# A change to a kernel

A Trainium2 kernel in Tile for eight cores. Each change is traced through the code before it is run; then its result is given, and at the end why.

## The inputs

From the reference program:

~~~python
D_MODEL = 1024
BATCH = 1
SEQ = 512
DEPTH = 1
D_PLE = 256
N_ATTN_HEADS = 8
HEAD_DIM = 64
D_ATTN = N_ATTN_HEADS * HEAD_DIM
N_GMLP_GROUPS = 8
GMLP_GROUP_DIM = 64
D_GMLP = N_GMLP_GROUPS * GMLP_GROUP_DIM
D_MIX = D_ATTN + D_GMLP
D_IN_PROJ = 3 * D_ATTN + 2 * D_GMLP
D_FF = 4 * D_MODEL
MOBA_BLOCK = 256
MOBA_TOPK = 3
Q_CHUNK = 128
GMLP_CHUNK = 128
ROPE_THETA = 500000.0
ROPE_DIM = HEAD_DIM // 4
NORM_EPS = 1e-6
NEG_INF = -1e30
kernel_name = "hymba_moba_gmlp_hybrid_layer"
_drawn_inputs = setup_float32
def setup_float32(seed: int = 0) -> dict:
    key = jax.random.key(0)
    ks = jax.random.split(key, 20)
    f32 = jnp.float32
    def nrm(k, shape, scale):
        return jax.random.normal(k, shape, f32) * scale
    def gain(k, shape):
        return 1.0 + 0.05 * jax.random.normal(k, shape, f32)
    return {
        "x": jax.random.normal(ks[0], (BATCH, SEQ, D_MODEL), f32),
        "p": jax.random.normal(ks[1], (DEPTH, BATCH, SEQ, D_PLE), f32),
        "mix_pre_g": gain(ks[2], (DEPTH, D_MODEL)),
        "w_in": nrm(ks[3], (DEPTH, D_MODEL, D_IN_PROJ), D_MODEL ** -0.5),
        "gmlp_ln_g": gain(ks[4], (DEPTH, D_GMLP)),
        "gmlp_ln_b": nrm(ks[5], (DEPTH, D_GMLP), 0.02),
        "w_s": nrm(ks[6], (DEPTH, N_GMLP_GROUPS, GMLP_CHUNK, GMLP_CHUNK), GMLP_CHUNK ** -0.5),
        "b_s": 1.0 + 0.1 * jax.random.normal(ks[7], (DEPTH, N_GMLP_GROUPS, GMLP_CHUNK), f32),
        "attn_out_g": gain(ks[8], (DEPTH, D_ATTN)),
        "gmlp_out_g": gain(ks[9], (DEPTH, D_GMLP)),
        "w_o": nrm(ks[10], (DEPTH, D_MIX, D_MODEL), D_MIX ** -0.5),
        "mix_post_g": gain(ks[11], (DEPTH, D_MODEL)),
        "mlp_pre_g": gain(ks[12], (DEPTH, D_MODEL)),
        "w_up": nrm(ks[13], (DEPTH, D_MODEL, D_FF), D_MODEL ** -0.5),
        "w_down": nrm(ks[14], (DEPTH, D_FF, D_MODEL), D_FF ** -0.5),
        "mlp_post_g": gain(ks[15], (DEPTH, D_MODEL)),
        "w_ple": nrm(ks[16], (DEPTH, D_PLE, D_MODEL), D_PLE ** -0.5),
        "w_ple_gate": nrm(ks[17], (DEPTH, D_MODEL, D_MODEL), D_MODEL ** -0.5),
        "b_ple_gate": nrm(ks[18], (DEPTH, D_MODEL), 0.02),
        "ple_post_g": gain(ks[19], (DEPTH, D_MODEL)),
    }
def setup_float32(seed=0):
    import zlib
    import numpy as np
    out = dict(_drawn_inputs(seed))
    spreads = {}
    factors = {}
    for name, (base, spread) in spreads.items():
        noise = np.random.default_rng([zlib.crc32(name.encode()), seed]).standard_normal(out[name].shape)
        drawn = base * np.exp(spread * noise) if base else spread * noise
        out[name] = __import__('jax').numpy.asarray(drawn.astype(out[name].dtype))
    for name, factor in factors.items():
        out[name] = (out[name] * factor).astype(out[name].dtype)
    return out
def setup_inputs():
    return {k: jnp.asarray(v).astype(jnp.bfloat16) for k, v in setup_float32(0).items()}
~~~

## The kernel

This version passes the check below. Lines that stand in the diff are not repeated here, as marked.

~~~python
import numpy as np
import ml_dtypes
from concourse import mybir
import concourse.bass as bass
F32 = mybir.dt.float32
BF = mybir.dt.bfloat16
AF = mybir.ActivationFunctionType
ALU = mybir.AluOpType
AX = mybir.AxisListType
W8 = ("core_a", "core_b", "hbm")
G8 = [list(range(8))]
EPS = 1e-6
NEG = -1e30
def input_shard_spec():
    return {
        "gmlp_ln_g": (None, W8),
        "gmlp_ln_b": (None, W8),
        "w_s": (None, W8, None, None),
        "b_s": (None, W8, None),
        "w_up": (None, None, W8),
        "w_down": (None, W8, None),
    }
def _tables():
    pos = np.arange(512, dtype=np.float32)
    half = 8
    inv = np.float32(500000.0) ** (-np.arange(half, dtype=np.float32) / np.float32(half))
    ang = pos[:, None] * inv[None, :].astype(np.float32)
    cos, sin = np.cos(ang), np.sin(ang)
    c16 = np.concatenate([cos, cos], 1).reshape(4, 128, 16).transpose(1, 0, 2)
    s16 = np.concatenate([-sin, sin], 1).reshape(4, 128, 16).transpose(1, 0, 2)
    i = np.arange(128)
    quad = (i[:, None] % 32 == i[None, :] % 32).astype(np.float32)
    f32 = np.concatenate([c16.reshape(128, 64), s16.reshape(128, 64), quad], 1).astype(np.float32)
    ident = np.eye(128, dtype=np.float32)
    cmask = np.where(i[None, :] <= i[:, None], 0.0, NEG).astype(np.float32)
    tril_t = (i[:, None] <= i[None, :]).astype(np.float32)
    sel = np.zeros((128, 2, 32), np.float32)
    for r in range(8):
        for k in range(16):
            for m in range(2):
                sel[r * 16 + k, m, m * 16 + k] = 1
    ind = np.zeros((128, 2), np.float32)
    ind[:64, 0] = 1
    ind[64:, 1] = 1
    ones = np.zeros((128, 64), np.float32)
    ones[0] = 1
    qind = np.zeros((128, 128), np.float32)
    for q in range(4):
        qind[q, q * 32:(q + 1) * 32] = 1
    b16 = np.concatenate([cmask, tril_t, sel.reshape(128, 64), ones, ind, qind], 1).astype(ml_dtypes.bfloat16)
    return f32, b16, ident.astype(ml_dtypes.bfloat16)
def kernel(tc, ins, outs):
    nc = tc.nc
    out = outs[0]
    V, S, P, T, SP = nc.vector, nc.scalar, nc.gpsimd, nc.tensor, nc.sync
    f32np, b16np, idnp = _tables()
    f32d = nc.inline_tensor(f32np, name="tab_f32")
    b16d = nc.inline_tensor(b16np, name="tab_b16")
    idd = nc.inline_tensor(idnp, name="tab_id")
    E = mybir.EngineType
    with tc.sbuf_pool(name="sb", bufs=1) as sb, tc.psum_pool(name="ps", bufs=1) as psp:
        def st(shape, dt, name, bufs=1):
            return sb.tile(shape, dt, name=name, bufs=bufs)
        def pa(shape=(128, 512), dt=F32):
            return psp.tile(list(shape), dt, name="pa", tag="pa", bufs=4)
# ... lines 66 to 78 stand in the diff
        bsr = st([1, 128], BF, "bsr")
        G4 = st([4, 4, 256], BF, "G4")
        xr = st([64, 1024], BF, "xr")
        psb = st([64, 256], BF, "psb")
        wo = st([128, 8, 1024], BF, "wo")
        wup = st([128, 8, 512], BF, "wup")
# ... lines 85 to 132 stand in the diff
        def load_psb():
            for i in range(2):
                SP.dma_start(out=psb[i * 32:(i + 1) * 32, :], in_=ins["p"][0, 0, bass.ds(pid_s * 32 + i * 256, 32), :])
        def load_ple():
            V.memset(wple[:, :, 0:1], 0.0)
            for k in range(2):
                SP.dma_start(out=wple[:, k, :], in_=ins["w_ple"][0, k * 128:(k + 1) * 128, :])
        def load_wgt(k):
            V.memset(wgt[:, k, 0:1], 0.0)
            SP.dma_start(out=wgt[:, k, :], in_=wgtv[:, k, :])
        wz = st([128, 512], BF, "wz")
        V.memset(wz[:], 0.5)
        ident = ident_t[:]
        cmask = cb[:, 0:128]
        trilt = cb[:, 128:256]
        sel = cb[:, 256:320].rearrange("p (m c) -> p m c", m=2)
        ones1 = cb[0:1, 320:384]
        ind = cb[:, 384:386]
        qind = cb[0:4, 386:514]
        C16 = cf[:, 0:64].rearrange("p (c o d) -> p c o d", c=4, o=1)
        S16 = cf[:, 64:128].rearrange("p (c o d) -> p c o d", c=4, o=1)
        quad = cf[:, 128:256]
        nhalf = st([128, 4], F32, "nhalf")
        V.memset(nhalf[:], -0.5)
        H = range(2)
        st_src = [st([128, 2, 6], F32, f"st_src{i}") for i in H]
        st_all = [st([128, 8, 2, 6], F32, f"st_all{i}") for i in H]
        mixT = [st([128, 256], BF, f"mixT{i}") for i in H]
        mixA = [st([128, 8, 32], BF, f"mixA{i}") for i in H]
        hTm = [st([128, 8, 32], BF, f"hTm{i}") for i in H]
        hTa = [st([128, 8, 8, 32], BF, f"hTa{i}") for i in H]
        part = [st([128, 1024], BF, f"part{m}") for m in range(4)]
        pall = [st([128, 1024], BF, f"pall{m}") for m in range(4)]
        ob = [st([128, 256], BF, f"ob{i}") for i in H]
        oall = [st([128, 8, 256], BF, f"oall{i}") for i in H]
        opieces = {0: ((0, 128),), 1: tuple((q * 32, q * 32 + 32) for q in range(4))}
        so = [t[:] for t in st_all + mixA + hTa + pall] + [oall[i][a:b] for i in H for a, b in opieces[i]]
        with tc.collective(replica_groups=G8, shared_outs=so, sems=len(so)) as cc, \
                tc.manual_schedule(engines={E.PE, E.DVE, E.Activation}):
            sem_it = iter(cc.sems)
            def bcast(dst, src, **kw):
                sm = next(sem_it)
                inc = cc.remote_dma_broadcast_einops(dst, src, remote_sem=sm, **kw)
                return sm, inc
            def warm(n, wp=None):
                if wp is None:
                    wp = pa()[:]
                for _ in range(n):
                    T.matmul(wp, lhsT=wz[:, 0:wp.shape[0]], rhs=wz[:, 0:wp.shape[1]], start=True, stop=True)
            def v2(name, w=1, dt=F32):
                return [st([128, w], dt, f"{name}{i}") for i in H]
# ... lines 184 to 195 stand in the diff
                jk = st([128, 1024], BF, "jk", bufs=2)
                acc = ssx[c // 2][:, c % 2:c % 2 + 1]
                if eng is S:
                    S.activation(jk[:], xs[c][:], AF.Square, accum_out=acc)
# ... lines 200 to 241 stand in the diff
            def qk_tr(i):
# ... lines 243 to 254 stand in the diff
                sp = sps[c] = pa()
                qT = qkT[c // 2][:, 0, (c % 2) * 128:(c % 2 + 1) * 128]
                lo = 0
                if c >= 2:
                    T.matmul(sp[:, 0:256], lhsT=qT, rhs=qkT[0][:, 1, :], start=True, stop=False)
                    lo = 256
                n = (c + 1) * 128
                T.matmul(sp[:, lo:n], lhsT=qT, rhs=qkT[c // 2][:, 1, 0:n - lo], start=(c < 2), stop=False)
                T.matmul(sp[:, c * 128:n], lhsT=ident, rhs=cmask, start=False, stop=True)
            prs = [st([128, 512], BF, f"pr{c}") for c in range(4)]
            pTs = [st([128, 4, 128], BF, f"pT{c}") for c in range(4)]
            nms = [st([128, 1], F32, f"nms{c}") for c in range(4)]
            rss = [st([128, 1], F32, f"rss{c}") for c in range(4)]
            ris = [st([128, 1], F32, f"ris{c}") for c in range(4)]
            def mx(c):
                V.tensor_reduce(nms[c][:], sps[c][:, 0:(c + 1) * 128], AX.X, ALU.max, negate=True)
            def ex(c):
                n = (c + 1) * 128
                S.activation(prs[c][:, 0:n], sps[c][:, 0:n], AF.Exp, bias=nms[c][:, 0:1], accum_out=rss[c][:])
            def psc(c, eng):
                n = (c + 1) * 128
                V.reciprocal(ris[c][:], rss[c][:])
                eng.tensor_scalar(prs[c][:, 0:n], prs[c][:, 0:n], ris[c][:, 0:1], None, ALU.mult)
            def ptr(c, cp):
                pps = pt([128, 4, 128])
# ... lines 280 to 302 stand in the diff
            vg = [st([128, 2, 64], BF, f"vg{i}") for i in H]
            def aggr(i):
                for j in H:
                    V.bn_aggr(mv[i][:, j, :], st_all[i][:, :, j, :])
                V.tensor_scalar(lv[i][:], mv[i][:, :, 1], EPS, None, ALU.add)
# ... lines 308 to 329 stand in the diff
                    T.matmul(gp[:], lhsT=qind, rhs=G4[:, j, :], start=True, stop=True)
                    S.copy(grow[j][:], gp[:])
                else:
                    i = j - 3
                    xp = pa([128, 256])
                    for q in range(4):
                        T.matmul(xp[q * 32:(q + 1) * 32, :], lhsT=ident[0:64, i * 32:(i + 1) * 32], rhs=xr[:, q * 256:(q + 1) * 256],
                                 start=True, stop=True)
                    S.copy(xmy[i][:], xp[:])
            mixG = [st([128, 8, 32], BF, f"mixG{i}") for i in H]
            sq = [st([128, 8, 32], BF, f"sq{i}") for i in H]
            mrag, rag = v2("mrag", 2), v2("rag", 2)
# ... lines 342 to 347 stand in the diff
            jv = st([128, 256], BF, "jv")
            def quad_sum(ss):
                pp = pm([128, 1])
# ... lines 351 to 360 stand in the diff
                for r in range(8):
                    for q in range(4):
                        T.matmul(rps[q * 32:(q + 1) * 32, :], lhsT=sq[i][:, r, :], rhs=ind, start=(r == 0), stop=(r == 7))
                V.tensor_scalar(mrag[i][:], rps[:], 1.0 / 512, EPS, ALU.mult, ALU.add)
                P.tensor_tensor(rag[i][:], mrag[i][:], nhalf[:, 0:2], ALU.pow)
            def wo_mm(i):
                psA[i], psB[i] = pa([128, 256]), pa([128, 256])
                for r in range(8):
                    for q in range(4):
                        for b, ps in ((0, psA[i]), (1, psB[i])):
                            T.matmul(ps[q * 32:(q + 1) * 32, :], lhsT=mixG[i][b * 64:(b + 1) * 64, r, :],
                                     rhs=wo[b * 64:(b + 1) * 64, r, q * 256:(q + 1) * 256], start=(r == 0), stop=(r == 7))
            def wo_b(i):
                S.activation(o1[i][:], psA[i][:], AF.Copy, scale=rag[i][:, 0:1])
                V.scalar_tensor_tensor(o[i][:], psB[i][:], rag[i][:, 1:2], o1[i][:], ALU.mult, ALU.add)
                V.scalar_tensor_tensor(jv[:], o[i][:], 1.0, o[i][:], ALU.mult, ALU.mult, accum_out=ss1[i][:])
                P.tensor_tensor(og[i][:], o[i][:], grow[0][:], ALU.mult)
            def wo_c(i):
                pp = quad_sum(ss1[i][:])
                V.tensor_scalar(m1[i][:], pp[:], 1.0 / 1024, EPS, ALU.mult, ALU.add)
                P.tensor_tensor(r1[i][:], m1[i][:], nhalf[:, 0:1], ALU.pow)
            def wo_d(i):
                V.scalar_tensor_tensor(h1b[i][:], og[i][:], r1[i][:, 0:1], xmy[i][:], ALU.mult, ALU.add)
                hps = pt([128, 2, 4, 32])
                for j in range(2):
# ... lines 386 to 391 stand in the diff
                V.scalar_tensor_tensor(h1[i][:], og[i][:], r1[i][:, 0:1], xmy[i][:], ALU.mult, ALU.add)
                V.scalar_tensor_tensor(jv[:], h1[i][:], 1.0, h1[i][:], ALU.mult, ALU.mult, accum_out=ss2[i][:])
            def h1_b(i):
                pp = quad_sum(ss2[i][:])
                V.tensor_scalar(t2_[i][:], pp[:], 1.0 / 1024, EPS, ALU.mult, ALU.add)
                V.scalar_tensor_tensor(e2[i][:], t2_[i][:], EPS, t2_[i][:], ALU.mult, ALU.mult)
            ple = v2("ple_", 256)
            pTt = st([128, 2, 64], BF, "pTt")
            ffT = st([128, 4, 4, 8, 16], BF, "ffT")
            def ple_tr():
                ppt = pt([128, 2, 64])
                for k in range(2):
                    T.transpose(ppt[:, k, :], psb[:, k * 128:(k + 1) * 128], ident[0:64, 0:64])
                V.tensor_copy(pTt[:], ppt[:])
            def ple_proj(i):
                plp = pa([128, 256])
                for k in range(2):
                    for q in range(4):
                        T.matmul(plp[q * 32:(q + 1) * 32, :], lhsT=pTt[:, k, i * 32:(i + 1) * 32], rhs=wple[:, k, q * 256:(q + 1) * 256],
                                 start=(k == 0), stop=(k == 1))
                S.activation(ple[i][:], plp[:], AF.Copy, scale=0.5)
            def up(i, f):
                ups = pa([128, 256])
                for k in range(8):
                    T.matmul(ups[:], lhsT=wup[:, k, f * 128:(f + 1) * 128], rhs=hTa[i][:, :, k, :], start=(k == 0), stop=(k == 7))
                rl1 = st([128, 256], F32, "relu", bufs=2)
                S.activation(rl1[:], ups[:], AF.Relu)
                rv = rl1[:].rearrange("p (r m k) -> p m r k", r=8, m=2)
                V.tensor_tensor(ffT[:, f, i * 2:i * 2 + 2], rv, rv, ALU.mult)
            def down(m, h):
                dn = pa()
                for f in range(4):
                    T.matmul(dn[:], lhsT=ffT[:, f, m].rearrange("p r k -> p (r k)"),
                             rhs=wdn[:, f, h * 512:(h + 1) * 512], start=(f == 0), stop=(f == 3))
                (V.tensor_copy if h == 0 else S.copy)(part[m][:, h * 512:(h + 1) * 512], dn[:])
# ... lines 427 to 467 stand in the diff
            def p_fin(i):
                pp = quad_sum(ss4[i][:])
                V.tensor_scalar(m4[i][:], pp[:], 1.0 / 1024, EPS, ALU.mult, ALU.add)
                P.tensor_tensor(r4[i][:], m4[i][:], nhalf[:, 0:1], ALU.pow)
                V.scalar_tensor_tensor(ob[i][:], tg[i][:], r4[i][:, 0:1], h2[i][:], ALU.mult, ALU.add)
                ov = out[0].rearrange("(i R r) (q f) -> i q r R f", R=8, i=2, q=4)
                sent = []
                for a, b in opieces[i]:
                    sent.append(bcast(oall[i][a:b], ob[i][a:b], repeat="R p f -> S p R f"))
                for (a, b), (sm, inc) in zip(opieces[i], sent):
                    cc.wait_inc(sm, inc, acquire=[oall[i][a:b]])
# ... lines 479 to 636 stand in the diff
~~~

## The check

Each version is built for the chip and then run in the instruction-level simulator with its race detector on. The run must end, and the outputs must be finite and agree with the reference within bounds. A version can fail by a data race, a semaphore race, a deadlock, NaN or inf, wrong values, a read of memory that it has not written, or a refusal by the build. The simulator fills memory that was never written with NaN and refuses most reads of bytes that still belong to an earlier tile. Tile gives a tile its slot at its first write; tiles of one tag take their slots in the order in which the code first writes them, while other ready work may be reordered; a deadlock over slots is found when the kernel is built. The race detector takes semaphore waits and drains, with what follows from them, as order. Queue order serves between TensorE's matmuls and transposes, except in the row-tile case below; on another engine it does not order a compute instruction's write after an earlier compute instruction's read, whatever the distance. It also counts as data races, when nothing orders them, two engines on one PSUM bank and 32-partition quadrant, reads included; two matmuls from different row tiles of one tiling mode into one bank and quadrant; and two Pool instructions in which different Q7 cores both read or both write the same 16 partitions, the cores being counted from each operand's start partition. A wait on an engine's compute instruction covers its earlier compute instructions. Most reads of SBUF or PSUM bytes last written under another tensor's name are refused, padding included.

## Change 1, to the kernel above

~~~diff
--- before.py
+++ after.py
@@ -66,13 +66,15 @@
         def pt(shape, dt=BF):
             return psp.tile(list(shape), dt, name="pt", tag="pt", bufs=2)
         def pm(shape, dt=F32):
-            return psp.tile(list(shape), dt, name="pm", tag="pm", bufs=2)
+            return psp.tile(list(shape), dt, name="pm", tag="pm", bufs=1)
+        def po(shape, dt=F32):
+            return psp.tile(list(shape), dt, name="po", tag="po", bufs=1)
         xs = [st([128, 1024], BF, f"x{c}") for c in range(4)]
         win = st([128, 8, 5, 64], BF, "win")
         ident_t = st([128, 128], BF, "ident")
         cb = st([128, 514], BF, "cb")
         cf = st([128, 256], F32, "cf")
-        gst = st([24, 128], BF, "gst")
+        gst = st([32, 128], BF, "gst")
         ws = st([128, 128], BF, "ws")
         lng = st([128, 64], BF, "lng")
         lnb = st([128, 64], BF, "lnb")
@@ -85,48 +87,51 @@
         wdn = st([128, 4, 1024], BF, "wdn")
         wple = st([128, 2, 1024], BF, "wple")
         wgt = st([128, 8, 1024], BF, "wgt")
-        S.preload_act_table(AF.Gelu)
         def load_x(eng, c):
             eng.dma_start(out=xs[c][:], in_=ins["x"][0, c * 128:(c + 1) * 128, :])
+        S.dma_start(out=ident_t[:], in_=idd[:])
         load_x(SP, 0)
-        S.dma_start(out=ident_t[:], in_=idd[:])
-        SP.dma_start(out=gst[0:8, :], in_=ins["mix_pre_g"][0].rearrange("(k p) -> k p", p=128))
         load_x(S, 1)
+        P.dma_start(out=gst[0:8, :], in_=ins["mix_pre_g"][0].rearrange("(k p) -> k p", p=128))
         pid_s = SP.partition_id()
+        pid_a = S.partition_id()
         w5 = ins["w_in"][0].rearrange("(kt p) (b h d) -> p kt b h d", p=128, b=5, h=8)
         for kt in range(8):
-            SP.dma_start(out=win[:, kt],
-                         in_=w5[:, kt, :, bass.ds(pid_s, 1), :].rearrange("p b o d -> p b (o d)"))
+            eng, pid = (SP, pid_s) if kt % 2 == 0 else (S, pid_a)
+            eng.dma_start(out=win[:, kt],
+                          in_=w5[:, kt, :, bass.ds(pid, 1), :].rearrange("p b o d -> p b (o d)"))
+        S.preload_act_table(AF.Gelu)
         SP.dma_start(out=cf[:], in_=f32d[:])
         load_x(SP, 2)
         SP.dma_start(out=cb[:], in_=b16d[:])
+        SP.dma_start(out=ws[:], in_=ins["w_s"][0, 0])
         load_x(SP, 3)
-        SP.dma_start(out=ws[:], in_=ins["w_s"][0, 0])
         P.dma_start(out=lnb[:], in_=ins["gmlp_ln_b"][0:1, :].broadcast_to([128, 64]))
         P.dma_start(out=bsr[:], in_=ins["b_s"][0, 0:1, :])
         P.dma_start(out=lng[:], in_=ins["gmlp_ln_g"][0:1, :].broadcast_to([128, 64]))
         P.dma_start(out=gst[16:24, 0:64], in_=ins["attn_out_g"][0].rearrange("(k p) -> k p", p=64))
         P.dma_start(out=gst[16:24, 64:128], in_=ins["gmlp_out_g"][0].rearrange("(k p) -> k p", p=64))
+        P.dma_start(out=gst[24:32, :], in_=ins["mlp_post_g"][0].rearrange("(k p) -> k p", p=128))
         P.dma_start(out=gst[8:16, :], in_=ins["mlp_pre_g"][0].rearrange("(k p) -> k p", p=128))
         for j, nm_ in enumerate(("mix_post_g", "mlp_post_g", "ple_post_g", "b_ple_gate")):
             P.dma_start(out=G4[:, j, :], in_=ins[nm_][0].rearrange("(q f) -> q f", q=4))
         wov = ins["w_o"][0].rearrange("(b r d) n -> b d r n", b=2, d=64)
         def load_wo(b, r):
             SP.dma_start(out=wo[b * 64:(b + 1) * 64, r:r + 2, :], in_=wov[b, :, r:r + 2, :])
-        load_wo(0, 0)
-        load_wo(1, 0)
-        for i in range(2):
-            SP.dma_start(out=xr[i * 32:(i + 1) * 32, :], in_=ins["x"][0, bass.ds(pid_s * 32 + i * 256, 32), :])
-        for r in range(2, 8, 2):
+        def load_wo2(r):
+            V.memset(wo[:, r:r + 2, 0:1], 0.0)
             load_wo(0, r)
             load_wo(1, r)
+        def load_xr():
+            V.memset(xr[:, 0:1], 0.0)
+            for i in range(2):
+                SP.dma_start(out=xr[i * 32:(i + 1) * 32, :], in_=ins["x"][0, bass.ds(pid_s * 32 + i * 256, 32), :])
         wupv = ins["w_up"][0].rearrange("(k p) n -> p k n", p=128)
         wdnv = ins["w_down"][0].rearrange("(k p) n -> p k n", p=128)
         wgtv = ins["w_ple_gate"][0].rearrange("(k p) n -> p k n", p=128)
-        def load_wup():
-            for k in range(0, 8, 2):
-                V.memset(wup[:, k:k + 2, 0:1], 0.0)
-                SP.dma_start(out=wup[:, k:k + 2, :], in_=wupv[:, k:k + 2, :])
+        def load_wup(k):
+            V.memset(wup[:, k:k + 2, 0:1], 0.0)
+            SP.dma_start(out=wup[:, k:k + 2, :], in_=wupv[:, k:k + 2, :])
         def load_wdn(f):
             V.memset(wdn[:, f, 0:1], 0.0)
             SP.dma_start(out=wdn[:, f, :], in_=wdnv[:, f, :])
@@ -184,12 +189,11 @@
             ssx = v2("ssx", 2)
             ms = v2("ms", 2)
             rx = v2("rx", 2)
-            A = [st([128, 320], BF, f"A{c}") for c in range(4)]
+            A = [st([128, 2, 320], BF, f"A{i}") for i in H]
             qkT = [st([64, 2, 256], BF, f"qkT{i}") for i in H]
             uT = [st([128, 256], BF, f"uT{i}") for i in H]
             xT = [st([128, 8, 128], BF, f"xT{c}") for c in range(4)]
-            gT_ps = pm([128, 24], BF)
-            gT = st([128, 24], F32, "gT")
+            gT = st([128, 32], F32, "gT")
             pj = {}
             tpx = {}
             def x_sq(c, eng):
@@ -200,42 +204,36 @@
                 else:
                     eng.scalar_tensor_tensor(jk[:], xs[c][:], 1.0, xs[c][:], ALU.mult, ALU.mult, accum_out=acc)
             def x_tr(c):
-                tpx[c] = pt([128, 8, 128])
+                tpx[c] = pt([128, 8, 128]) if c < 2 else pa([128, 8, 128], BF)
                 for k in range(8):
                     T.transpose(tpx[c][:, k, :], xs[c][:, k * 128:(k + 1) * 128], ident)
-            def x_cp(c, cp, a=0, b=8):
-                cp(xT[c][:, a:b, :], tpx[c][:, a:b, :])
+            def x_cp(c, a=0, b=8):
+                V.tensor_tensor(xT[c][:, a:b, :], tpx[c][:, a:b, :],
+                                gT[:, a:b].rearrange("p (k o) -> p k o", o=1).broadcast_to([128, b - a, 128]), ALU.mult)
             def x_r(i):
                 V.tensor_scalar(ms[i][:], ssx[i][:], 1.0 / 1024, EPS, ALU.mult, ALU.add)
                 P.tensor_tensor(rx[i][:], ms[i][:], nhalf[:, 0:2], ALU.pow)
-            def fold(k):
-                V.tensor_scalar(win[:, k, 0, :], win[:, k, 0, :], gT[:, k:k + 1], 0.125, ALU.mult, ALU.mult)
-                V.tensor_scalar(win[:, k, 1:5, :], win[:, k, 1:5, :], gT[:, k:k + 1], None, ALU.mult)
             def proj(ks, cs):
                 for k in ks:
                     for c in cs:
                         T.matmul(pj[c][:], lhsT=xT[c][:, k, :], rhs=win[:, k].rearrange("p b d -> p (b d)"),
                                  start=(k == 0), stop=(k == 7))
             def evac(c):
-                V.tensor_scalar(A[c][:, 0:192], pj[c][:, 0:192], rx[c // 2][:, c % 2:c % 2 + 1], None, ALU.mult)
+                V.tensor_scalar(A[c // 2][:, c % 2, 0:192], pj[c][:, 0:192], rx[c // 2][:, c % 2:c % 2 + 1], None, ALU.mult)
             def gelu(c):
-                S.activation(A[c][:, 192:320], pj[c][:, 192:320], AF.Gelu, scale=rx[c // 2][:, c % 2:c % 2 + 1])
-            def rope(c):
-                qk = A[c][:, 0:128].rearrange("p (b d) -> p b d", b=2)
-                t1 = st([128, 2, 16], F32, "t1", bufs=4)
-                t2 = st([128, 2, 16], F32, "t2", bufs=4)
-                return [
-                    lambda: V.tensor_tensor(t1[:], qk[:, :, 0:16], C16[:, c].broadcast_to([128, 2, 16]), ALU.mult),
-                    lambda: V.tensor_tensor(t2[:, :, 0:8], qk[:, :, 8:16], S16[:, c, :, 0:8].broadcast_to([128, 2, 8]), ALU.mult),
-                    lambda: V.tensor_tensor(t2[:, :, 8:16], qk[:, :, 0:8], S16[:, c, :, 8:16].broadcast_to([128, 2, 8]), ALU.mult),
-                    lambda: V.tensor_tensor(qk[:, :, 0:16], t1[:], t2[:], ALU.add)]
-            def rope2(i):
-                a, b = rope(2 * i), rope(2 * i + 1)
-                for f in a[:3] + b[:3] + a[3:] + b[3:]:
-                    f()
+                S.activation(A[c // 2][:, c % 2, 192:320], pj[c][:, 192:320], AF.Gelu, scale=rx[c // 2][:, c % 2:c % 2 + 1])
+            def rope(i):
+                qk = A[i][:, :, 0:128].rearrange("p c (b d) -> p c b d", b=2)
+                t1 = st([128, 2, 2, 16], F32, "t1", bufs=2)
+                t2 = st([128, 2, 2, 16], F32, "t2", bufs=2)
+                cs = slice(2 * i, 2 * i + 2)
+                V.tensor_tensor(t1[:], qk[:, :, :, 0:16], C16[:, cs].broadcast_to([128, 2, 2, 16]), ALU.mult)
+                V.tensor_tensor(t2[:, :, :, 0:8], qk[:, :, :, 8:16], S16[:, cs, :, 0:8].broadcast_to([128, 2, 2, 8]), ALU.mult)
+                V.tensor_tensor(t2[:, :, :, 8:16], qk[:, :, :, 0:8], S16[:, cs, :, 8:16].broadcast_to([128, 2, 2, 8]), ALU.mult)
+                V.tensor_tensor(qk[:, :, :, 0:16], t1[:], t2[:], ALU.add)
             def stats(i):
                 for j in H:
-                    V.bn_stats(st_src[i][:, j, :], A[2 * i + j][:, 256:320])
+                    V.bn_stats(st_src[i][:, j, :], A[i][:, j, 256:320])
                 sm, inc = bcast(st_all[i][:].rearrange("p r c s -> p r (c s)"), st_src[i][:].rearrange("p c s -> p (c s)"),
                                 repeat="R p f -> S p R f")
                 cc.wait_inc(sm, inc, acquire=[st_all[i][:]])
@@ -243,12 +241,15 @@
                 qps = pt([64, 2, 2, 128])
                 for j in H:
                     for b in H:
-                        T.transpose(qps[:, b, j, :], A[2 * i + j][:, b * 64:(b + 1) * 64], ident)
-                V.tensor_copy(qkT[i][:], qps[:].rearrange("p b j d -> p b (j d)"))
+                        T.transpose(qps[:, b, j, :], A[i][:, j, b * 64:(b + 1) * 64], ident)
+                V.tensor_scalar(qkT[i][:, 0, :], qps[:, 0].rearrange("p j d -> p (j d)"), 0.125, None, ALU.mult)
+                V.tensor_copy(qkT[i][:, 1, :], qps[:, 1].rearrange("p j d -> p (j d)"))
+            for i in H:
+                V.memset(uT[i][0:64, :], 1.0)
             def u_tr(i):
                 ups = pt([128, 2, 128])
                 for j in H:
-                    T.transpose(ups[64:128, j, :], A[2 * i + j][:, 192:256], ident)
+                    T.transpose(ups[64:128, j, :], A[i][:, j, 192:256], ident)
                 S.copy(uT[i][64:128, :], ups[64:128].rearrange("p j d -> p (j d)"))
             sps = {}
             def scores(c):
@@ -280,23 +281,22 @@
                 for k in range(c + 1):
                     T.transpose(pps[:, k, :], prs[c][:, k * 128:(k + 1) * 128], ident)
                 cp(pTs[c][:, 0:c + 1, :], pps[:, 0:c + 1, :])
-            psO, psG = {}, {}
+            psM = {}
             wsT = st([128, 128], BF, "wsT")
             def ws_prep():
                 wsT_ps = pt([128, 128])
                 T.transpose(wsT_ps[:], ws[:], ident)
                 V.tensor_tensor(wsT[:], wsT_ps[:], trilt, ALU.mult)
             def g_bias(i):
-                psO[i] = pm([128, 256])
-                psG[i] = pm([128, 256])
+                psM[i] = po([128, 256])
                 w2 = wsT[:].rearrange("p (o t) -> p o t", o=1).broadcast_to([128, 2, 128])
                 b2 = bsr[:].rearrange("p (o t) -> p o t", o=1).broadcast_to([1, 2, 128])
-                T.matmul(psG[i][64:128, :], lhsT=lnb[:], rhs=w2, start=True, stop=False)
-                T.matmul(psG[i][64:128, :], lhsT=ones1, rhs=b2, start=False, stop=False)
+                T.matmul(psM[i][64:128, :], lhsT=lnb[:], rhs=w2, start=True, stop=False)
+                T.matmul(psM[i][64:128, :], lhsT=ones1, rhs=b2, start=False, stop=False)
             def pv(c):
                 j = c % 2
                 for k in range(c + 1):
-                    T.matmul(psO[c // 2][0:64, j * 128:(j + 1) * 128], lhsT=A[k][:, 128:192], rhs=pTs[c][:, k, :], start=(k == 0), stop=(k == c))
+                    T.matmul(psM[c // 2][0:64, j * 128:(j + 1) * 128], lhsT=A[k // 2][:, k % 2, 128:192], rhs=pTs[c][:, k, :], start=(k == 0), stop=(k == c))
             mv = [st([128, 2, 2], F32, f"mv{i}") for i in H]
             lv, rl = v2("lv", 2), v2("rl", 2)
             vn = [st([128, 2, 64], BF, f"vn{i}") for i in H]
@@ -308,22 +308,21 @@
                 P.tensor_tensor(rl[i][:], lv[i][:], nhalf[:, 0:2], ALU.pow)
             def ln_apply(i):
                 for j in H:
-                    V.tensor_scalar(vn[i][:, j, :], A[2 * i + j][:, 256:320], mv[i][:, j, 0:1], rl[i][:, j:j + 1], ALU.subtract, ALU.mult)
+                    V.tensor_scalar(vn[i][:, j, :], A[i][:, j, 256:320], mv[i][:, j, 0:1], rl[i][:, j:j + 1], ALU.subtract, ALU.mult)
                 V.tensor_tensor(vg[i][:], vn[i][:], lng[:].rearrange("p (o d) -> p o d", o=1).broadcast_to([128, 2, 64]), ALU.mult)
             def g_mm(i):
                 for j in H:
-                    T.matmul(psG[i][64:128, j * 128:(j + 1) * 128], lhsT=vg[i][:, j, :], rhs=wsT[:], start=False, stop=(j == 1))
+                    T.matmul(psM[i][64:128, j * 128:(j + 1) * 128], lhsT=vg[i][:, j, :], rhs=wsT[:], start=False, stop=(j == 1))
             def mix_out(i):
-                S.copy(mixT[i][0:64, :], psO[i][0:64, :])
-                V.tensor_tensor(mixT[i][64:128, :], psG[i][64:128, :], uT[i][64:128, :], ALU.mult)
+                V.tensor_tensor(mixT[i][:], psM[i][:], uT[i][:], ALU.mult)
                 sm, inc = bcast(mixA[i][:], mixT[i][:].rearrange("p (s f) -> p s f", s=8), rearrange="R p S f -> S p R f")
                 cc.wait_inc(sm, inc, acquire=[mixA[i][:]])
             grow = [st([128, 256], F32, f"grow{j}") for j in range(3)]
             xmy = v2("xmy", 256)
             def gains():
-                gT_ps2 = pt([128, 24])
-                T.transpose(gT_ps2[:], gst[:], ident[0:24, 0:24])
-                V.tensor_copy(gT[:, 8:24], gT_ps2[:, 8:24])
+                gT_ps2 = pt([128, 32])
+                T.transpose(gT_ps2[:], gst[:], ident[0:32, 0:32])
+                V.tensor_copy(gT[:, 8:32], gT_ps2[:, 8:32])
             def rows(j):
                 if j < 3:
                     gp = pa([128, 256])
@@ -342,6 +341,7 @@
             psA, psB = {}, {}
             o1, o, og, h1 = v2("o1_", 256), v2("o_", 256), v2("og_", 256), v2("h1_", 256)
             h1b = v2("h1b_", 256, BF)
+            h1T = [st([128, 8, 32], BF, f"h1T{i}") for i in H]
             ss1, m1, r1 = v2("ss1_"), v2("m1_"), v2("r1_")
             ss2, t2_, e2 = v2("ss2_"), v2("tt2_"), v2("e2_")
             jq = st([128, 256], BF, "jq")
@@ -351,10 +351,7 @@
                 T.matmul(pp[:], lhsT=quad, rhs=ss, start=True, stop=True)
                 return pp
             def wo_a(i):
-                if i == 0:
-                    V.tensor_tensor(sq[i][:], mixA[i][:], mixA[i][:], ALU.mult)
-                else:
-                    S.activation(sq[i][:], mixA[i][:], AF.Square)
+                S.activation(sq[i][:], mixA[i][:], AF.Square)
                 V.tensor_tensor(mixG[i][:], mixA[i][:], gT[:, 16:24].rearrange("p (r o) -> p r o", o=1).broadcast_to([128, 8, 32]), ALU.mult)
             def wo_stat(i):
                 rps = pm([128, 2])
@@ -386,6 +383,7 @@
                     T.transpose(hps[:, j].rearrange("p q i -> p (q i)"), h1b[i][:, j * 128:(j + 1) * 128], ident)
                 V.tensor_tensor(hTm[i][:].rearrange("p (q j) i -> p q j i", j=2), hps[:].rearrange("p j q i -> p q j i"),
                                 gT[:, 8:16].rearrange("p (q j o) -> p q j o", q=4, o=1).broadcast_to([128, 4, 2, 32]), ALU.mult)
+                S.copy(h1T[i][:].rearrange("p (q j) i -> p q j i", j=2), hps[:].rearrange("p j q i -> p q j i"))
                 sm, inc = bcast(hTa[i][:].rearrange("p r k i -> p r (k i)"), hTm[i][:].rearrange("p k i -> p (k i)"), repeat="R p f -> S p R f")
                 cc.wait_inc(sm, inc, acquire=[hTa[i][:]])
             def h1_a(i):
@@ -427,41 +425,47 @@
             def send(m):
                 sm, inc = bcast(pall[m][:], part[m][:], rearrange="R (S i) f -> S (R i) f")
                 cc.wait_inc(sm, inc, acquire=[pall[m][:]])
-            yps, zps = {}, {}
+            yps, zps, yTp, zcp = {}, {}, {}, {}
             yg, h2, th, t4, tg = v2("yg_", 256), v2("h2_", 256), v2("th_", 256), v2("t4_", 256), v2("tg_", 256)
-            h2b = v2("h2b_", 256, BF)
-            h2T = [st([128, 8, 32], BF, f"h2T{i}") for i in range(2)]
+            zh, zc = v2("zh_", 256), v2("zc_", 256)
+            yT = [st([128, 8, 32], BF, f"yT{i}") for i in H]
             ss3, m3, s3, ss4, m4, r4 = v2("ss3_"), v2("m3_"), v2("s3_"), v2("ss4_"), v2("m4_"), v2("r4_")
-            def p_sum(i):
-                yp = yps[i] = pa([128, 256])
-                for mm in range(2):
+            def gate_mm(zp, lT, first):
+                for k in range(8):
                     for q in range(4):
-                        T.matmul(yp[q * 32:(q + 1) * 32, :], lhsT=sel[:, mm, :], rhs=pall[i * 2 + mm][:, q * 256:(q + 1) * 256],
-                                 start=(mm == 0), stop=(mm == 1))
-            def p_sq(i):
+                        T.matmul(zp[q * 32:(q + 1) * 32, :], lhsT=lT[:, k, :], rhs=wgt[:, k, q * 256:(q + 1) * 256],
+                                 start=(first and k == 0), stop=(k == 7))
+            def z_h(i):
+                zp = pa([128, 256])
+                T.matmul(zp[:], lhsT=qind, rhs=G4[:, 3, :], start=True, stop=False)
+                gate_mm(zp, h1T[i], False)
+                S.copy(zh[i][:], zp[:])
+            def y_tr(i, mm):
+                if mm == 0:
+                    yTp[i] = po([128, 8, 32])
+                    yps[i] = pt([128, 256], F32)
+                for k in range(8):
+                    T.matmul(yTp[i][:, k, mm * 16:(mm + 1) * 16], lhsT=pall[i * 2 + mm][:, k * 128:(k + 1) * 128],
+                             rhs=sel[:, mm, mm * 16:(mm + 1) * 16], start=True, stop=True)
+            def y_row(i, mm):
+                for q in range(4):
+                    T.matmul(yps[i][q * 32:(q + 1) * 32, :], lhsT=sel[:, mm, :], rhs=pall[i * 2 + mm][:, q * 256:(q + 1) * 256],
+                             start=(mm == 0), stop=(mm == 1))
+            def y_ev(i):
+                V.tensor_tensor(yT[i][:], yTp[i][:], gT[:, 24:32].rearrange("p (k o) -> p k o", o=1).broadcast_to([128, 8, 32]), ALU.mult)
+            def y_gate(i):
+                zcp[i] = pa([128, 256])
+                gate_mm(zcp[i], yT[i], True)
+            def y_norm(i):
                 S.activation(jq[:], yps[i][:], AF.Square, accum_out=ss3[i][:])
-                V.tensor_tensor(yg[i][:], yps[i][:], grow[1][:], ALU.mult)
-            def p_norm(i):
                 pp = quad_sum(ss3[i][:])
                 V.tensor_scalar(m3[i][:], pp[:], 1.0 / 1024, e2[i][:, 0:1], ALU.mult, ALU.add)
                 P.tensor_tensor(s3[i][:], m3[i][:], nhalf[:, 0:1], ALU.pow)
-                V.scalar_tensor_tensor(h2b[i][:], yg[i][:], s3[i][:, 0:1], h1[i][:], ALU.mult, ALU.add)
-            def p_tr(i):
-                hps = pt([128, 2, 4, 32])
-                for j in range(2):
-                    T.transpose(hps[:, j].rearrange("p q i -> p (q i)"), h2b[i][:, j * 128:(j + 1) * 128], ident)
-                V.tensor_copy(h2T[i][:].rearrange("p (q j) i -> p q j i", j=2), hps[:].rearrange("p j q i -> p q j i"))
+                V.tensor_tensor(yg[i][:], yps[i][:], grow[1][:], ALU.mult)
                 V.scalar_tensor_tensor(h2[i][:], yg[i][:], s3[i][:, 0:1], h1[i][:], ALU.mult, ALU.add)
-            def p_bias(i):
-                zp = zps[i] = pa([128, 256])
-                T.matmul(zp[:], lhsT=qind, rhs=G4[:, 3, :], start=True, stop=False)
-            def p_gate(i):
-                for k in range(8):
-                    for q in range(4):
-                        T.matmul(zps[i][q * 32:(q + 1) * 32, :], lhsT=h2T[i][:, k, :], rhs=wgt[:, k, q * 256:(q + 1) * 256],
-                                 start=False, stop=(k == 7))
             def p_sig(i):
-                S.activation(th[i][:], zps[i][:], AF.Tanh, scale=0.5)
+                V.scalar_tensor_tensor(zc[i][:], zcp[i][:], s3[i][:, 0:1], zh[i][:], ALU.mult, ALU.add)
+                S.activation(th[i][:], zc[i][:], AF.Tanh, scale=0.5)
                 V.scalar_tensor_tensor(t4[i][:], th[i][:], 1.0, ple[i][:], ALU.add, ALU.mult)
                 S.activation(jq[:], t4[i][:], AF.Square, accum_out=ss4[i][:])
                 V.tensor_tensor(tg[i][:], t4[i][:], grow[2][:], ALU.mult)
@@ -479,158 +483,179 @@
                     for q in range(a // 32, b // 32):
                         (SP if q % 2 == 0 or i == 0 else S).dma_start(out=ov[i, q], in_=oall[i][q * 32:(q + 1) * 32])
             pj[0], pj[1] = pa([128, 320]), pa([128, 320])
-            warm(6, pj[0][:])
-            T.transpose(gT_ps[:, 0:8], gst[0:8, :], ident[0:8, 0:8])
-            V.tensor_copy(gT[:, 0:8], gT_ps[:, 0:8])
+            wq = pa()
+            warm(5, wq[:])
+            gT_ps = pt([128, 8])
+            T.transpose(gT_ps[:], gst[0:8, :], ident[0:8, 0:8])
+            V.tensor_copy(gT[:, 0:8], gT_ps[:])
             for c in H:
-                x_sq(c, S)
+                x_sq(c, (V, S)[c])
                 x_tr(c)
-                warm(1, pj[0][:])
-                x_cp(c, V.tensor_copy)
+                warm(1, wq[:])
+            x_cp(0, 0, 4)
+            x_cp(0, 4, 8)
+            proj(range(2), [0])
+            warm(1, wq[:])
+            x_cp(1, 0, 4)
             x_r(0)
-            warm(2, pj[0][:])
-            for k in range(8):
-                fold(k)
-                proj([k], [0, 1])
+            x_cp(1, 4, 8)
+            proj(range(2), [1])
+            warm(1, wq[:])
+            for k in range(2, 8, 2):
+                proj(range(k, k + 2), [0])
+                proj(range(k, k + 2), [1])
+                warm(1, wq[:])
             evac(0)
             gelu(0)
             evac(1)
             gelu(1)
+            x_sq(2, S)
             S.preload_act_table(AF.Exp)
-            rope2(0)
+            x_tr(2)
+            rope(0)
             qk_tr(0)
             stats(0)
+            load_wo2(0)
+            load_xr()
             scores(0)
             scores(1)
-            x_tr(2)
             u_tr(0)
-            ws_prep()
-            g_bias(0)
+            x_cp(2, 0, 4)
             mx(0)
             ex(0)
             mx(1)
+            load_wo2(2)
             ex(1)
-            x_sq(2, S)
-            aggr(0)
-            x_cp(2, V.tensor_copy, 0, 4)
+            x_tr(3)
+            x_sq(3, S)
+            ws_prep()
             psc(0, V)
             psc(1, V)
+            load_wo2(4)
             ptr(0, V.tensor_copy)
             ptr(1, V.tensor_copy)
+            g_bias(0)
+            aggr(0)
+            x_cp(2, 4, 8)
+            pj[2], pj[3] = pa([128, 320]), pa([128, 320])
             pv(0)
             pv(1)
             ln_apply(0)
             g_mm(0)
+            proj(range(8), [2])
             mix_out(0)
-            load_wup()
-            load_wdn(0)
-            x_cp(2, S.copy, 4, 8)
-            x_sq(3, S)
+            load_wo2(6)
+            load_wup(0)
+            load_wup(2)
             S.preload_act_table(AF.Gelu)
+            x_r(1)
+            x_cp(3)
+            proj(range(8), [3])
             gains()
-            x_tr(3)
-            x_r(1)
-            x_cp(3, V.tensor_copy)
-            pj[2], pj[3] = pa([128, 320]), pa([128, 320])
-            proj(range(8), [2])
             rows(0)
             rows(3)
-            wo_a(0)
             evac(2)
             gelu(2)
+            wo_a(0)
+            evac(3)
+            gelu(3)
+            rope(1)
+            load_wup(4)
+            load_wup(6)
             wo_stat(0)
             wo_mm(0)
-            proj(range(8), [3])
-            wo_b(0)
-            evac(3)
-            gelu(3)
-            S.preload_act_table(AF.Exp)
-            wo_c(0)
-            rope2(1)
-            wo_d(0)
-            for f in range(1, 4):
-                load_wdn(f)
-            load_psb()
-            load_ple()
             qk_tr(1)
             stats(1)
+            load_wdn(0)
+            load_wdn(1)
+            wo_b(0)
+            S.preload_act_table(AF.Exp)
             scores(2)
+            wo_c(0)
             scores(3)
+            wo_d(0)
+            load_wdn(2)
             u_tr(1)
             mx(2)
             ex(2)
             mx(3)
             ex(3)
+            psc(2, V)
+            psc(3, V)
+            load_wdn(3)
+            ptr(2, S.copy)
+            ptr(3, V.tensor_copy)
             g_bias(1)
+            aggr(1)
+            pv(2)
+            pv(3)
+            ln_apply(1)
+            g_mm(1)
+            mix_out(1)
+            load_psb()
+            load_ple()
+            h1_a(0)
             rows(1)
             rows(2)
             rows(4)
-            aggr(1)
-            psc(2, V)
-            psc(3, V)
-            ptr(2, S.copy)
             up(0, 0)
-            ptr(3, V.tensor_copy)
-            pv(2)
-            pv(3)
-            ln_apply(1)
+            h1_b(0)
             up(0, 1)
-            g_mm(1)
-            mix_out(1)
-            h1_a(0)
-            up(0, 2)
-            load_wgt(0)
-            up(0, 3)
-            h1_b(0)
-            load_wgt(1)
             wo_a(1)
             wo_stat(1)
             wo_mm(1)
+            wo_b(1)
+            load_wgt(0)
+            load_wgt(1)
+            up(0, 2)
+            wo_c(1)
+            up(0, 3)
+            wo_d(1)
             load_wgt(2)
-            wo_b(1)
+            h1_a(1)
             down(0, 0)
+            h1_b(1)
             load_wgt(3)
-            wo_c(1)
+            load_wgt(4)
             down(0, 1)
             send(0)
-            wo_d(1)
-            load_wgt(4)
+            load_wgt(5)
             down(1, 0)
-            load_wgt(5)
-            ple_tr()
             down(1, 1)
             send(1)
-            h1_a(1)
             load_wgt(6)
             load_wgt(7)
+            up(1, 0)
+            up(1, 1)
+            ple_tr()
             ple_proj(0)
             ple_proj(1)
-            up(1, 0)
-            h1_b(1)
-            up(1, 1)
-            p_sum(0)
-            p_sq(0)
             up(1, 2)
-            p_norm(0)
             up(1, 3)
-            p_bias(0)
-            p_tr(0)
+            z_h(0)
+            y_tr(0, 0)
+            y_row(0, 0)
+            y_tr(0, 1)
+            y_row(0, 1)
+            y_ev(0)
             down(2, 0)
             down(2, 1)
             send(2)
+            y_norm(0)
             down(3, 0)
             down(3, 1)
             send(3)
-            p_gate(0)
+            z_h(1)
+            y_gate(0)
             p_sig(0)
-            p_sum(1)
-            p_sq(1)
-            warm(2)
-            p_norm(1)
-            p_bias(1)
+            y_tr(1, 0)
+            y_row(1, 0)
             p_fin(0)
-            warm(3)
-            p_tr(1)
-            p_gate(1)
+            warm(4)
+            y_tr(1, 1)
+            y_row(1, 1)
+            y_ev(1)
+            y_gate(1)
+            y_norm(1)
             p_sig(1)
             p_fin(1)
~~~

### Trace

1. Diff hunks.
 - Pools: `pm` 2→1 bank, new `po` with 1; `gst` 24→32 rows.
 - Loads: half of `win` goes to the S queue with `pid_a`; `gst[24:32]` gets mlp_post_g; `wo`, `xr` and `wup` loads move behind V memsets.
 - Tiles: `A` is paired `[128,2,320]`; `gT` has 32 columns.
 - The `fold` of the gain into `win` goes; `x_cp` multiplies it into `xT`. The 0.125 moves to `qk_tr`. `rope` is batched.
 - `psO`/`psG` merge into `psM` (tag po); rows 0:64 of `uT` are 1.0.
 - `wo_a` squares on S only; `wo_d` also writes `h1T`.
 - The tail becomes `z_h`, `y_tr`, `y_row`, `y_ev`, `y_gate`, `y_norm`.
 - The main order is rewritten.

2. PSUM space. pa 4 + pt 2 + pm 1 + po 1 = 8 banks, which is all that the Trainium skill's PSUM page gives. Largest new tiles: `tpx[2]` is 8·128·2 = 2048 bytes, one bank; `yTp` is 8·32·4 = 1024 bytes; `yps` is 1024. All fit.

3. Can the single `pm` slot deadlock? Its users in order are `wo_stat(0)`, `wo_c(0)`, `h1_b(0)`, `wo_stat(1)`, `wo_c(1)`, `h1_b(1)`, `y_norm(0)`, `p_fin(0)`, `y_norm(1)`, `p_fin(1)`. Each reads its tile with a V `tensor_scalar` inside the same function, before the next first write. `po`: `psM[0]` dies in `mix_out(0)`, before `g_bias(1)`; `psM[1]` dies in `mix_out(1)`, before `y_tr(0, 0)`; `yTp[0]` dies in `y_ev(0)`, before `y_tr(1, 0)`. No cycle.

4. pa slots in first-write order. `wq`, `pj[0]`, `pj[1]` and `tpx[2]` fill four. `scores(0)` and `scores(1)` need two: `wq` is finished after its last warm, and `pj[0]`, `pj[1]` after `evac`/`gelu`, all issued earlier. `x_tr(3)` takes the next; live now are `tpx[2]`, `sp0`, `sp1`, `tpx[3]`. `pj[2]` is first written after `x_cp(2, 4, 8)`, `ex(0)` and `ex(1)`, so slots are free. `rows(0)` and `rows(3)` follow `x_cp(3)`, making four with `pj[2]` and `pj[3]`. `wo_mm(0)` needs two; `evac`/`gelu` of 2 and 3 and the row copies precede it. `wo_b(0)` frees them before `scores(2)`. Later, `wo_b(1)` precedes `up(0, 2)`; `z_h` releases with `S.copy`, and `zcp[0]` in `p_sig(0)` before `warm(4)`. No read that would free a slot stands behind the write needing it.

5. pt: `gT_ps`, `tpx[0]`, then `tpx[1]` after `V.tensor_copy(gT[:, 0:8], gT_ps[:])`, issued earlier. `yps[0]` lives from `y_row(0, 0)` to `y_norm(0)`, with no other pt tile between; `yps[1]` likewise.

6. Do the two halves of `psM` destroy each other's accumulation? `g_bias` starts on partitions 64:128; `pv(0)` and `pv(1)` start on 0:64. The PSUM page says a start clears bits in the 2 KiB bank only on the written quadrants. So `pv` clears quadrants 0–1, and `g_mm` with `start=False` still adds to the bias in 2–3. `pv(1)` clears the bits of `pv(0)`'s finished columns, leaving the data. `mix_out` then reads all 128 rows after both. `uT[0:64]` comes from `V.memset(uT[i][0:64, :], 1.0)`, and 64:128 from `S.copy`. One PSUM input, legal. Numerically the upper half is multiplied by 1.

7. Gain move. `x_cp` multiplies `tpx[:, k, :]` by `gT[:, k]`, indexed by feature k·128+p: the same product that `fold` put in `win`. `gT[:, 0:8]` is written before the first `x_cp`. The factor 0.125 was on block b=0; `qps[:, 0]` is b=0 since the transposes write `qps[:, b, j, :]`. Scaling after rope is linear and 0.125 is exact.

8. `rope(1)`: `cs` = 2:4, C16 slice [128,2,1,16] broadcast to [128,2,2,16]; `qk` is [128,c,b,64], three free dims. `hTm`'s multiply uses three free dims too. Columns 0:8 read 8:16 with the −sin table, 8:16 read 0:8 with +sin, before the final add overwrites `qk`; Tile adds the waits.

9. Loads. `load_wo2(0)` memsets `wo[:, 0:2, 0:1]` on all partitions, then both half DMAs overwrite. Calls 0,2,4,6 all stand before `wo_mm(0)`. `load_xr` precedes `rows(3)`; `load_wup` 0,2,4,6 precede `up(0, 0)`; wdn 0–3 precede `down(0, 0)`; wgt 0–7 precede `z_h(0)`. `win` odd kt uses S's own `pid_a`, matching the issuing queue. All 32 `gst` rows are loaded before `gains`, whose copy fills `gT[:, 8:32]`.

10. `y_tr`: out [128,16], lhsT `pall[i * 2 + mm]` columns k·128.., rhs `sel[:, mm, mm*16:+16]`, where partition r·16+j has a 1 in column j. The result sums r. For mm=1, k=7 it writes columns 16:32 of block 7. Each start clears bits only; nothing accumulates, so earlier data remain. K=128 throughout: one row tile.

11. Tail algebra. Old gate: (y·g·s3 + h1)·W + b. New: s3·((y·g)·W) + (h1·W + b). `yT` has g from `gT[:, 24:32]`, k·128+p, which is mlp_post_g. `h1T` column (q j) is feature q·256+j·128+p = k·128+p. `zh` has the bias through qind. s3 is per partition q·32+token, matching `zcp`. `y_norm(i)` precedes `p_sig(i)` for both i; `h1_b(1)` gives `e2[1]` early enough. Only bf16 rounding places differ.

12. PSUM collisions: `hps` is read by V, then `S.copy(h1T…)`; `yps` by S, then V. Is that a same-bank race? Both readers name one tile, and Tile serialises same-bank pairs of two engines within a tensor. PE writes meanwhile go to other banks.

13. Broadcasts: `stats(1)` now precedes `wo_d(0)`, so semaphores are handed out in another order, identically on every core. Count: 2+2+2+4+1+4 = 15 = len(so). Each wait follows its own send, so no cross-core cycle shows.

14. Activation tables: `x_sq(2, S)` and `wo_a(0)` run Square under the Gelu set; the ScalarE page names cheap functions as filler in every set, and Square already ran under Gelu in the earlier `x_sq`. `jq` is written by S only; SBUF growth is a few KiB, far from the limit.

15. Weighing: no step leaves a fault. The riskiest access is `mix_out`'s read of the shared `psM` bank, closed by quadrant-wise clearing and the `uT` memset; next is the single `pm` slot, closed by reads inside each function. A pass is forecast.

Verdict before the run: it passes the check (chance of passing: 84 in 100).

### Result

The version passed the check.

## Why change 1 passed

A near version deadlocked:

~~~text
concourse.bass_interp.DeadlockException: Deadlock detected!
Tile pt_432 (needed by I-433, InstMatmult from kernel.py::286) is waiting for a slot of tag 'pt' (without tag= or offset=, a tile's tag is its name) of pool 'ps' (bufs=2); all of that tag's slots are held by pt_371, pt_421.
If the tiles on a line above must be live at the same time, raise bufs= for their tag or give some of them another tag.
Core 0, ins I-434, InstTensorTensor from kernel.py::287 deadlocked waiting for instruction I-433, InstMatmult from kernel.py::286 to complete in instruction I-434
[cut]
~~~

From that version to this one:

~~~diff
--- before.py
+++ after.py
@@ -93,11 +93,13 @@
         load_x(SP, 0)
         load_x(S, 1)
-        S.preload_act_table(AF.Gelu)
         P.dma_start(out=gst[0:8, :], in_=ins["mix_pre_g"][0].rearrange("(k p) -> k p", p=128))
         pid_s = SP.partition_id()
+        pid_a = S.partition_id()
         w5 = ins["w_in"][0].rearrange("(kt p) (b h d) -> p kt b h d", p=128, b=5, h=8)
-        for a, b in ((0, 2), (2, 4), (4, 6), (6, 8)):
-            SP.dma_start(out=win[:, a:b],
-                         in_=w5[:, a:b, :, bass.ds(pid_s, 1), :].rearrange("p k b o d -> p k b (o d)"))
+        for kt in range(8):
+            eng, pid = (SP, pid_s) if kt % 2 == 0 else (S, pid_a)
+            eng.dma_start(out=win[:, kt],
+                          in_=w5[:, kt, :, bass.ds(pid, 1), :].rearrange("p b o d -> p b (o d)"))
+        S.preload_act_table(AF.Gelu)
         SP.dma_start(out=cf[:], in_=f32d[:])
         load_x(SP, 2)
@@ -203,5 +205,5 @@
                     eng.scalar_tensor_tensor(jk[:], xs[c][:], 1.0, xs[c][:], ALU.mult, ALU.mult, accum_out=acc)
             def x_tr(c):
-                tpx[c] = pt([128, 8, 128])
+                tpx[c] = pt([128, 8, 128]) if c < 2 else pa([128, 8, 128], BF)
                 for k in range(8):
                     T.transpose(tpx[c][:, k, :], xs[c][:, k * 128:(k + 1) * 128], ident)
@@ -488,5 +490,5 @@
             V.tensor_copy(gT[:, 0:8], gT_ps[:])
             for c in H:
-                x_sq(c, S)
+                x_sq(c, (V, S)[c])
                 x_tr(c)
                 warm(1, wq[:])
~~~

The place most likely to break is the `pt` tag with `bufs=2`. In the near version `x_tr(2)` and `x_tr(3)` both drew from it. `tpx[2]` stays live until `x_cp(2, 4, 8)`, which stands on V after `ws_prep()`; `tpx[3]` stays live until `x_cp(3)`, later still. `ws_prep()` then needs a third `pt` tile for `T.transpose(wsT_ps[:], ws[:], ident)`, and V stops at `V.tensor_tensor(wsT[:], wsT_ps[:], trilt, ALU.mult)`, in front of the very copies that would free a slot.

The message fits: the matmult I-433 lacks a `pt` slot and the tensor-tensor I-434 waits for it. It gives the holders only as pt_371 and pt_421. By the code they are `tpx[2]` and `tpx[3]`: every other `pt` tile written by then has its last read ahead of `ws_prep()`.

The line that prevents this is `pt([128, 8, 128]) if c < 2 else pa([128, 8, 128], BF)`. In `pa` (four slots) `tpx[2]`, two score tiles and `tpx[3]` make exactly four. `ex(0)`, `ex(1)` and `x_cp(2, 4, 8)` end three of them before `pj[2]` is first written. The `win` and `x_sq` edits touch no `pt` tile.

The rule, that a tile needs a free slot of its tag and an engine under `tc.manual_schedule` keeps its written order, comes from the code and the message. The near version gives no program for a chip.

The trace in hindsight. The forecast was right. No step that carries the verdict is false, but two details are. Step 1 says that the `wup` loads move behind V memsets, yet `load_wup` had its `V.memset` before the change and is now only split by `k`. Step 6 says that the upper half is multiplied by 1, but the ones stand in rows 0:64 of `uT`, the attention half, while rows 64:128 are multiplied by the copied u. Step 4 decided it: it counts `tpx[2]`, two score tiles and `tpx[3]` as the four `pa` slots and sees three of them end before `pj[2]`. Step 5 lists `gT_ps`, `tpx[0]` and `tpx[1]`, then jumps to `yps`. It leaves out `qk_tr(0)`, `u_tr(0)`, `ws_prep()` and the `ptr` calls, the stretch where the near version stopped, and step 1 does not list the move of `tpx` to `pa`. Step 14 leans partly on the earlier `x_sq` for Square under the Gelu set. The pass settles the slot doubts of steps 3 to 5 for the build and the quadrant sharing of step 6 for the simulator; a chip was not run.

To carry over. When a reordering keeps a PSUM tile live across other first writes of its tag, walk every user of that tag between its first write and its last read, and check that, where no other slot of the tag is free or can come free, the last read does not stand on an engine behind an instruction that needs the next slot or waits for one that does.
